# A change to a kernel

A Trainium2 kernel in raw Bass. Each change is traced through the code before it is run; then its result is given, and at the end why.

## The inputs

From the reference program:

~~~python
D_MODEL = 2048
BATCH = 1
SEQ = 256
DEPTH = 1
DEC_BATCH = 1
DEC_SEQ = 64
PAST_LEN = 256
CHUNK = 64
N_HEADS = 8
QK_NOPE = 128
ROPE_DIM = 64
V_DIM = 128
Q_LORA = 512
KV_LORA = 512
ATTN_W = N_HEADS * V_DIM
CONV_CH = D_MODEL - ATTN_W
D_MIX = ATTN_W + CONV_CH
CONV_W = 3
D_IN = Q_LORA + KV_LORA + ROPE_DIM + 3 * CONV_CH
IN_SPLITS = (Q_LORA, Q_LORA + KV_LORA, Q_LORA + KV_LORA + ROPE_DIM,
             Q_LORA + KV_LORA + ROPE_DIM + CONV_CH, Q_LORA + KV_LORA + ROPE_DIM + 2 * CONV_CH)
N_GROUPS = 4
EXPERTS_PER_GROUP = 8
N_EXPERTS = N_GROUPS * EXPERTS_PER_GROUP
TOP_K = 2
D_FF_EXPERT = 512
MOE_BLOCK = 128
QBLK = 128
ROPE_THETA = 10000.0
EPS = 1e-6
ATTN_SCALE = (QK_NOPE + ROPE_DIM) ** -0.5
kernel_name = 'hymba_mla_shortconv_hiermoe_stream_step'
~~~

The reference program's inputs, by name, type and shape:

~~~text
x_prompt: float32 [1, 256, 2048]
x_sample: float32 [1, 64, 2048]
cache_kv_latent: float32 [1, 1, 256, 512]
cache_k_rope: float32 [1, 1, 256, 64]
state_conv: float32 [1, 1, 2, 1024]
norm_mix: float32 [1, 2048]
w_in: float32 [1, 2048, 4160]
norm_q: float32 [1, 512]
w_uq: float32 [1, 512, 1536]
norm_kv: float32 [1, 512]
w_uk: float32 [1, 512, 8, 128]
w_uv: float32 [1, 512, 8, 128]
conv_w: float32 [1, 3, 1024]
norm_attn_out: float32 [1, 1024]
norm_conv_out: float32 [1, 1024]
w_o: float32 [1, 2048, 2048]
norm_ffn: float32 [1, 2048]
w_router_group: float32 [1, 2048, 4]
b_router_group: float32 [1, 4]
w_router_expert: float32 [1, 2048, 4, 8]
b_router_expert: float32 [1, 4, 8]
w_gate: float32 [1, 32, 2048, 512]
w_up: float32 [1, 32, 2048, 512]
w_down: float32 [1, 32, 512, 2048]
norm_final: float32 [2048]
~~~

## The kernel

This version passes the check below. Parts that the changes do not touch are left out, as marked.

~~~python
from contextlib import ExitStack
import concourse.bass as bass
from concourse import mybir
F32 = mybir.dt.float32
F32R = mybir.dt.float32r
I32 = mybir.dt.int32
U32 = mybir.dt.uint32
ALU = mybir.AluOpType
ACT = mybir.ActivationFunctionType
AX = mybir.AxisListType.X
P = 128
D = 2048
SEQ, DEC, PAST = 256, 64, 256
T = SEQ + DEC
TILES = ((0, 128), (128, 128), (256, 64))
CHUNK = 64
H = 8
NOPE, ROPE, VD = 128, 64, 128
# ... lines 19 to 22 left out
KC = D // P
# ... lines 24 to 34 left out
RB = 6
# ... lines 36 to 38 left out
C_ID, C_ROT, C_TRI, C_DUP, C_DROT = 0, 128, 256, 384, 512
C_FOLD, C_THR, C_IOTA, C_COS = 640, 704, 704 + MAXB, 704 + MAXB + P
C_SIN = C_COS + T
C_ALL = C_SIN + T
P_MIX, P_Q, P_KV, P_CONV, P_AO, P_CO, P_ST, P_FFN = 0, 16, 20, 24, 48, 56, 64, 80
P_ALL = 96
W_CQ, W_KV, W_KR, W_CONV, W_UV, W_PAIR, W_O = 0, 2, 4, 5, 17, 18, 22
W_END = 30
SPLIT_SLOTS = 4
def slot_of_item(n):
    return n % SPLIT_SLOTS if n < W_UV else (n - W_UV + 1) % (SPLIT_SLOTS - 1)
def projections():
    p = [(f"cq{m}", W_CQ + m // 2, P * (m % 2), P) for m in range(LC)]
    p += [(f"ckv{m}", W_KV + m // 2, P * (m % 2), P) for m in range(LC)]
    p += [("kr", W_KR, 0, ROPE)]
    for j in range(NCH // 2):
        p += [(f"{name}{2 * j + i}", W_CONV + 3 * j + k, P * i, P) for k, name in enumerate("ChB") for i in range(2)]
    return p
EARLY = ["wo0_0", "wo0_1"]
# ... lines 58 to 64 stand in the diff
        jobs += [(f"C{2 * j + k}", "act") for k in range(2)]
        if j == 0:
            jobs += [("krdup", "dve"), ("krrot", "dve")]
        jobs += [(f"h{2 * j + k}", "dve") for k in range(2)]
        jobs += [(f"B{2 * j + k}", "dve") for k in range(2)]
        if j == 0:
            jobs += [("okv0", "act"), ("okv1", "act"), ("okv2", "act"), ("okr", "act")]
    jobs += [(f"V{t}_{v}", "act") for t in range(5) for v in range(2)]
    jobs += [("ulast", "act")]
    def pair_jobs(p):
        return ([(f"qr{p}", "act")] + [(f"q{2 * p + i}", "act") for i in range(2)]
                + [(f"K{2 * p}_0", "dve"), (f"qrot{p}", "dve"), (f"K{2 * p}_1", "dve")]
                + [(f"K{2 * p + 1}_{s}", "dve") for s in range(2)])
    jobs += pair_jobs(0)
    for p in range(H // 2):
        jobs += [(f"S{2 * p + i}{s}", "act") for i in range(2) for s in "ab"]
        if p + 1 < H // 2:
            jobs += pair_jobs(p + 1)
        jobs += [(f"PT{2 * p + i}{s}", "dve") for i in range(2) for s in "ab"]
        jobs += [(f"PV{2 * p + i}", "act") for i in range(2)]
    for n in range(4):
        jobs += [(f"wo{n}_{i}", "dve") for i in range(3)]
# ... lines 87 to 90 left out
def trunk_layer_kernel(nc: bass.Bass, a):
    jobs = psum_jobs()
    job_index = {name: i for i, (name, _) in enumerate(jobs)}
    drain_count = {}
    for name, engine in jobs:
        drain_count[name] = 1 + sum(1 for n, e in jobs[:job_index[name]] if e == engine)
# ... lines 97 to 111 left out
    with ExitStack() as ctx:
        def sb(name, shape, dt=F32):
            return ctx.enter_context(nc.sbuf_tensor(name, shape, dt))
        def sem(name):
            return ctx.enter_context(nc.semaphore(name))
# ... lines 117 to 119 left out
        hreg = sb("hreg", [P, 3 * D])
# ... lines 121 to 125 left out
        w_lo = nc.alloc_sbuf_tensor_at("w_lo", [P, 2, KC, P], F32R, offset=parts_at + 4 * 2 * KC * P)
        xT_lo = nc.alloc_sbuf_tensor_at("xT_lo", [P, KC, T], F32R, offset=hreg_at)
        xT_hi = nc.alloc_sbuf_tensor_at("xT_hi", [P, KC, T], F32R, offset=hreg_at + 4 * 3 * D)
        mix = sb("mix", [P, KC, T])
        assert nc.sbuf_base == ring_at + 4 * (SLOTS * SLOT + 6 * D + KC * T)
# ... lines 131 to 133 left out
        const = sb("const", [P, C_ALL])
        par = sb("par", [P, P_ALL])
        ones = sb("ones", [P, P])
        work = sb("work", [P, 4960])
        small = sb("small", [P, 64])
        tables = sb("tables", [1, 4, NE], I32)
        ps = ctx.enter_context(nc.psum_tensor("ps", [P, 8, 512], F32))
        ident = const[:, C_ID:C_ID + P]
        cos, sin = const[:, C_COS:C_COS + T], const[:, C_SIN:C_SIN + T]
        xtile = hreg[:, :].rearrange("p (i d) -> p i d", i=3)
        mix_at = hreg_at + 4 * 6 * D
        o_hi = nc.alloc_sbuf_tensor_at("o_hi", [P, 4, 2, 512], F32R, offset=parts_at)
        o_lo = nc.alloc_sbuf_tensor_at("o_lo", [P, 4, 2, 512], F32R, offset=parts_at + 4 * SLOT)
        m_hi = nc.alloc_sbuf_tensor_at("m_hi", [P, KC, SEQ], F32R, offset=parts_at - 4 * SLOT)
# ... lines 148 to 154 stand in the diff
        ckrstage = work[:, 1024:1280].rearrange("p (i r) -> p i r", i=2)
        csb = work[:, 0:2 * T].rearrange("p (i t) -> p i t", i=2)
        UE = T + 4
        uext = work[:, 640:640 + NCH * UE].rearrange("p (c u) -> p c u", c=NCH)
        cv = work[:, 3232:3232 + UE - 2]
        sq = work[:, 3554:3554 + 2 * T].rearrange("p (i t) -> p i t", i=2)
        rs = work[:, 4194:4194 + T]
        rot_a = work[:, 4514:4514 + T]
        rot_b = mix[:, KC - 1, :]
# ... lines 164 to 166 left out
        xss, xsd, xrs = small[:, 32:35], small[:, 35:38], small[:, 38:41]
        okv = mflat[:, 0:3 * KL].rearrange("p (i l) -> p i l", i=3)
        okr = mflat[:, 1536:1536 + 3 * ROPE].rearrange("p (i r) -> p i r", i=3)
        oul = hreg[0:32, 5120:5120 + P]
        acc_conv, acc_att = hreg[:, 5248:5248 + T], hreg[:, 5568:5568 + T]
        par_rows = work[0:P_ALL, 1280:1280 + P]
        vals = hreg[:, 0:5 * CH].rearrange("p (k v) -> p k v", k=5)
# ... lines 174 to 225 left out
        xx = mflat[:, 2624:3136].rearrange("p (c j s) -> p c j s", c=4, j=4)
        gTx = mflat[:, 3136:3456]
        yx = mflat[:, 3456:3968]
        hTx = mflat[:, 3968:4096].rearrange("p (c s) -> p c s", c=4)
        gsbx = mflat[:, 4096:4608]
        eq, eqg, eqx = (work[:, 2560 + 192 * k:2752 + 192 * k].rearrange("p (i k s) -> p i k s", i=3, k=2) for k in range(3))
        pick, pickr, pickx, pickrx = (work[:, 3136 + 96 * k:3232 + 96 * k].rearrange("p (i s) -> p i s", i=3) for k in range(4))
        gpick, gpickx = (work[:, 3520 + 384 * k:3904 + 384 * k].rearrange("p (i s) -> p i s", i=3) for k in range(2))
# ... lines 234 to 246 stand in the diff
        kr_ready, conv_squared, heads_summed = sem("kr_ready"), sem("conv_squared"), sem("heads_summed")
        sq_summed, pool_step = sem("sq_summed"), sem("pool_step")
        ulast_ready = sem("ulast_ready")
        q_ready, max_ready, p_ready = sem("q_ready"), sem("max_ready"), sem("p_ready")
        wo_half_used = sem("wo_half_used")
        s_xagain, s_router, s_gffn, s_gfin = sem("s_xagain"), sem("s_router"), sem("s_gffn"), sem("s_gfin")
        hg_ready, h_squared, logits_full = sem("hg_ready"), sem("h_squared"), sem("logits_full")
        wr_scaled = sem("wr_scaled")
        hot_ready, route_in, route_act, route_pe = sem("hot_ready"), sem("route_in"), sem("route_act"), sem("route_pe")
        routed = sem("routed")
        dve_step = sem("dve_step")
        conv_summed = sem("conv_summed")
        gates_ready, x_gates = sem("gates_ready"), sem("x_gates")
        pick_ready, gathered, g_copied, transposed = sem("pick_ready"), sem("gathered"), sem("g_copied"), sem("transposed")
        xg_ready, weights_used, h_copied, folded = sem("xg_ready"), sem("weights_used"), sem("h_copied"), sem("folded")
        silu_ready, hT_ready, y_copied = sem("silu_ready"), sem("hT_ready"), sem("y_copied")
        gt_full, gt_copied, comb_full, comb_added = sem("gt_full"), sem("gt_copied"), sem("comb_full"), sem("comb_added")
        x_pick, x_gathered, x_copied, x_transposed = sem("x_pick"), sem("x_gathered"), sem("x_copied"), sem("x_transposed")
        x_ready, x_hcopied, x_folded = sem("x_ready"), sem("x_hcopied"), sem("x_folded")
        x_silu, x_hT, x_ycopied, extra_used = sem("x_silu"), sem("x_hT"), sem("x_ycopied"), [sem(f"extra_used{s}") for s in range(3)]
        x_gtfull, x_gtcopied, x_full, x_added = sem("x_gtfull"), sem("x_gtcopied"), sem("x_full"), sem("x_added")
        blk_step, x_step = sem("blk_step"), sem("x_step")
        fin_squared, fin_rooted, fin_ready = sem("fin_squared"), sem("fin_rooted"), sem("fin_ready")
        s_out, s_stage, s_final = sem("s_out"), sem("s_stage"), sem("s_final")
        xp, xs = a["x_prompt"][0], a["x_sample"][0]
        x_src = (xp[0:128, :], xp[128:256, :], xs)
# ... lines 273 to 277 left out
        def bank(name):
            return ps[:, bank_of[name], :]
        def full(name):
            return job_index[name] + 1
        def claim(pe, name):
            before = before_of[name]
            if before is not None:
                engine = dict(jobs)[before]
                pe.wait_ge(drained[engine], drain_count[before])
            return bank(name)
        def slot_count(n):
            return 32 * sum(1 for k in range(n + 1) if slot_of_item(k) == slot_of_item(n))
        def expert_count(s):
            return 16 + 32 * sum(1 for k in range(W_END) if slot_of_item(k) == s)
        def wslot(n):
            return ring[:, slot_of_item(n), :]
        def w_raw(u, half):
            _, n, col, width = splits[u]
            w = wslot(n)[:, 0:KC * (256 if width == P else width)].rearrange("p (c n) -> p c n", c=KC)
            return w[:, 8 * half:8 * half + 8, col:col + width]
        def o_raw(v):
            w = wslot(W_O + v // 4).rearrange("p (c n) -> p c n", c=8)
            return w[:, 2 * (v % 4):2 * (v % 4) + 2, :]
        def wait_pair_used(engine, v):
            if v % 8 == 7:
                engine.wait_ge(psum_full, full(f"wo{v // 8}_1"))
            else:
                engine.wait_ge(o_used, v + 1 - v // 8)
        def phase1_weights():
            def cols(n, first, count, last):
                v = wslot(n)[:, 0:KC * count].rearrange("p (c n) -> p c n", c=KC)
                return n, [(v[:, k:k + 8, :], w_in[:, k:k + 8, first:first + count]) for k in (0, 8)], last
            for m in range(2):
                yield cols(W_CQ + m, 256 * m, 256, f"cq{2 * m + 1}")
# ... lines 312 to 337 left out
        def late_loads(sp):
            sp.wait_ge(psum_full, full(f"K{H - 1}_1"))
            sp.dma_start(wr[:, :, 0:G], a["w_router_group"][0].rearrange("(c p) e -> p c e", p=P)).then_inc(s_router, 16)
            sp.dma_start(wr[:, :, G:G + NE],
                         a["w_router_expert"][0].rearrange("(c p) g e -> p c (g e)", p=P)).then_inc(s_router, 16)
            sp.dma_start(brow[:, 0:G], a["b_router_group"].to_broadcast([P, G])).then_inc(s_router, 16)
            sp.dma_start(brow[:, G:G + NE],
                         a["b_router_expert"].rearrange("a g e -> a (g e)").to_broadcast([P, NE])).then_inc(s_router, 16)
            sp.dma_start(gain, a["norm_ffn"].to_broadcast([P, D])).then_inc(s_gffn, 16)
            sp.wait_ge(psum_full, full(f"PV{H - 1}"))
            sp.wait_ge(s_stage, 64)
            sp.wait_ge(ssq_full, 4)
            for i, (t0, tn) in enumerate(TILES):
                sp.dma_start(xtile[0:tn, i, :], x_src[i]).then_inc(s_xagain, 16)
        used_by = {n: last for n, _, last in w1}
        item_before = {}
        holder = {s: None for s in range(SLOTS)}
        for n in range(W_END):
            item_before[n] = holder[slot_of_item(n)]
            holder[slot_of_item(n)] = n
        def wait_slot_free(sp, last):
            if last in split_index:
                sp.wait_ge(w_lo_ready, 2 * split_index[last] + 2)
            elif last.startswith("half"):
                sp.wait_ge(wo_half_used, int(last[4:]) + 1)
            else:
                sp.wait_ge(psum_full, full(last))
# ... lines 365 to 379 stand in the diff
                wait_slot_free(sp, used_by[holder[i]] if i < SPLIT_SLOTS - 1 else "wo3_2")
                src = rows_of(i // 2, a[("w_gate", "w_up", "w_down")[i // 2]][0, 0])
                sp.dma_start(ring[:, i, :], src[:, SLOT * (i % 2):SLOT * (i % 2 + 1)]).then_inc(slot_full[i], 16)
            sp.wait_ge(routed, 4)
            with sp.Fori(1, NE) as e:
                used = sp.value_load(tables[0:1, 3, bass.ds(e, 1)], min_val=1, max_val=65)
                for m in range(3):
                    sp.wait_ge(weights_used, e * 3 + (m + 1 - 3))
                    sp.wait_ge(extra_used[m], used)
                    w = a[("w_gate", "w_up", "w_down")[m]][0, bass.ds(e, 1)].rearrange("a b c -> (a b) c")
                    sp.dma_start(ring[:, 2 * m:2 * m + 2, :].rearrange("p s n -> p (s n)"), rows_of(m, w)).then_inc(slot_full[2 * m], 16)
            for i, (t0, tn) in enumerate(TILES):
                sp.wait_ge(fin_ready, i + 1)
                out = a["y_prompt"][0][t0:t0 + tn, :] if i < 2 else a["y_sample"][0]
                sp.dma_start(out, xtile[0:tn, i, :]).then_inc(s_final, 16)
            sp.wait_ge(s_final, 48)
            sp.wait_ge(s_out, 64)
            sp.wait_ge(s_stage, 64)
        @block.gpsimd
        def _(pool):
            pool.dma_start(par_rows[P_CO:P_CO + 8, :], a["norm_conv_out"].rearrange("a (c p) -> (a c) p", p=P)).then_inc(s_par_pool, 16)
            pool.dma_start(par_rows[P_CONV:P_CONV + 24, :],
# ... lines 402 to 407 stand in the diff
                               a["cache_k_rope"][0, 0].rearrange("(i p) r -> p i r", p=P)).then_inc(s_cache, 16)
            steps = [0]
            for which, (squares, last) in enumerate(((sq_q, "cq3"), (sq_kv, "ckv3"))):
                pool.wait_ge(drained["act"], drain_count[last])
                for m in range(1, LC):
                    ins = pool.tensor_tensor(squares[:, 0, :], squares[:, 0, :], squares[:, m, :], ALU.add)
                    if m < LC - 1:
# ... lines 415 to 418 left out
            pool.wait_ge(drained["act"], drain_count["okr"])
# ... lines 420 to 423 left out
            def running_sum(acc, count, ready, summed):
                for c in range(count):
                    ready(c)
                    src = sq[:, c % 2, :]
                    if c:
                        pool.wait_ge(summed, c)
                        ins = pool.tensor_tensor(acc, acc, src, ALU.add)
                    else:
                        ins = pool.tensor_copy(acc, src)
                    ins.then_inc(summed, 1)
            running_sum(acc_conv, NCH, lambda c: pool.wait_ge(conv_squared, c + 1), conv_summed)
            pool.wait_ge(drained["act"], drain_count["ulast"])
            for s, name in enumerate(("conv_prompt", "conv_sample")):
                for k in range(2):
                    r = 2 * s + k
                    pool.dma_start(a[name][0, 0, k:k + 1].rearrange("a (c p) -> (a c) p", p=P),
                                   hreg[8 * r:8 * r + 8, 5120:5120 + P]).then_inc(s_stage, 16)
            running_sum(acc_att, H, lambda h: pool.wait_ge(drained["act"], drain_count[f"PV{h}"]), heads_summed)
            pool.wait_ge(hg_ready, 12)
            pool.dma_start(gain, a["norm_final"].rearrange("(a d) -> a d", a=1).to_broadcast([P, D])).then_inc(s_gfin, 16)
        @block.tensor
# ... lines 445 to 463 stand in the diff
                width = splits[u][3]
# ... lines 465 to 472 stand in the diff
                    pe.matmul(out, hi, xT_lo[:, c, :], start=False, stop=False)
                    last = pe.matmul(out, lo, xT_hi[:, c, :], start=False, stop=c == KC - 1)
                last.then_inc(psum_full, 1)
            def sum_squares(summed, count, src, bank):
                pe.wait_ge(summed, count)
                pe.matmul(ps[:, bank, 0:T], ones[:, :], src, start=True, stop=True).then_inc(ssq_full, 1)
            for m in range(LC):
                project(f"cq{m}")
            for m in range(LC):
                project(f"ckv{m}")
                if m == 1:
                    pe.wait_ge(s_ones, 2)
                    sum_squares(sq_summed, 1, sq_q[:, 0, :], SSQ_BANK)
            project("kr")
            pe.wait_ge(s_cache, 48)
            for i in range(2):
                b = claim(pe, f"cc{i}")
                for c in range(LC):
                    last = pe.transpose(b[:, P * c:P * (c + 1)], cstage[:, i, P * c:P * (c + 1)], ident)
                last.then_inc(psum_full, 1)
            b = claim(pe, "ckr")
            for i in range(2):
                last = pe.transpose(b[:, P * i:P * (i + 1)], ckrstage[:, i, :], ident)
            last.then_inc(psum_full, 1)
            for j in range(NCH // 2):
# ... lines 498 to 503 stand in the diff
                        project(f"{name}{2 * j + i}")
                        if j == k == i == 0:
                            sum_squares(sq_summed, 2, sq_kv[:, 0, :], ACC_BANK)
                if j == 0:
                    pe.wait_ge(normed, 2 * LC)
                    for i, (t0, tn) in enumerate(TILES):
                        b = claim(pe, f"okv{i}")
                        for m in range(LC):
                            last = pe.transpose(b[0:tn, P * m:P * (m + 1)], ckv[:, m, t0:t0 + tn], ident)
                        last.then_inc(psum_full, 1)
                    pe.wait_ge(kr_ready, 1)
                    b = claim(pe, "okr")
                    for i, (t0, tn) in enumerate(TILES):
                        last = pe.transpose(b[0:tn, ROPE * i:ROPE * (i + 1)], krt[0:ROPE, t0:t0 + tn], ident[0:ROPE, 0:ROPE])
# ... lines 518 to 520 left out
            pe.wait_ge(drained["act"], drain_count["cc1"])
            for k, (k0, kn) in enumerate(KT):
                for v in range(2):
                    b = claim(pe, f"V{k}_{v}")
# ... lines 525 to 531 left out
            pe.transpose(claim(pe, "ulast")[0:32, 0:P], small[:, 0:32], ident).then_inc(psum_full, 1)
            def queries_and_keys(p):
# ... lines 534 to 547 left out
                for i in range(2):
                    for s, (k0, kn) in enumerate(((0, 256), (256, 320))):
# ... lines 550 to 553 left out
                        if i == s == 0:
                            pe.wait_ge(drained["act"], drain_count[f"qr{p}"])
                            pe.matmul(claim(pe, f"qrot{p}")[:, 0:T], const[:, C_ROT:C_ROT + P], qraw, start=True, stop=True).then_inc(psum_full, 1)
            def scores(h):
# ... lines 558 to 560 left out
                pe.wait_ge(drained["dve"], drain_count[f"K{h}_1"])
                pe.wait_ge(drained["act"], drain_count[f"q{h}"])
# ... lines 563 to 581 left out
            def attend(h):
                b, pt = claim(pe, f"PV{h}"), ptb[h % 2]
                pe.wait_ge(drained["dve"], drain_count[f"PT{h}b"])
# ... lines 585 to 594 left out
            pe.wait_ge(drained["act"], drain_count["ckr"])
            def output_pair(n, half, j0):
                b = [bank(f"wo{n}_{i}") for i in range(2)]
                v = 8 * n + 4 * half + j0 // 2
                if n == 0:
                    pe.wait_ge(m_lo_ready, NCH * half + j0 + 2)
                pe.wait_ge(o_lo_ready, v + 1)
                for j in (j0, j0 + 1):
                    c = 8 * (1 - half) + j
                    first, final = half == 0 and j == 0, half == 1 and j == 7
# ... lines 605 to 614 left out
            def output_third(n, half):
# ... lines 616 to 620 left out
                last.then_inc(psum_full if half else wo_half_used, 1)
# ... lines 622 to 637 left out
            def output(n):
# ... lines 639 to 642 left out
                for half in range(2):
                    wait_weights(W_O + 2 * n + half)
# ... lines 645 to 652 left out
            def router_transpose(n, i):
                tn = TILES[i][1]
                pe.wait_ge(drained["dve"], drain_count[f"wo{n}_{i}"])
# ... lines 656 to 660 left out
            def router_logits(n, i):
                tn = TILES[i][1]
                pe.wait_ge(drained["act"], drain_count[f"rt{n}_{i}"])
# ... lines 664 to 712 left out
            def matrix_full(m, e):
                pe.wait_ge(slot_full[2 * m], e * 16 + expert_count(2 * m))
                pe.wait_ge(slot_full[2 * m + 1], expert_count(2 * m + 1))
# ... lines 716 to 814 left out
            pe.wait_ge(g_copied, 1)
            gathered_T(gsb, 1, transposed)
            pe.wait_ge(routed, 4)
            expert(0, slice(0, 1), True)
            with pe.Fori(1, NE) as e:
                expert(e, bass.ds(e, 1), False)
        @block.scalar
# ... lines 822 to 827 stand in the diff
                act.dma_start(par_rows[first:first + n, :], src.rearrange("a (c p) -> (a c) p", p=P)).then_inc(s_par, 16)
            act.wait_ge(s_ones, 2)
# ... lines 830 to 855 stand in the diff
                for m in range(LC):
                    split_hi(split_index[f"{name}{m}"] + 2)
                    if name == "ckv" and m == 3:
                        act.wait_ge(ssq_full, 1)
                        root_of("q", ps[:, SSQ_BANK, 0:T], QL)
                    act.wait_ge(psum_full, full(f"{name}{m}"))
                    act.copy(dst[:, m, 0:T], bank(f"{name}{m}")[:, 0:T])
                    drain("", act.activation(sqd[:, m, :], bank(f"{name}{m}")[:, 0:T], ACT.Square))
            latent("cq", cq, sq_q)
            latent("ckv", ckv, sq_kv)
            split_hi(split_index["kr"] + 2)
            act.wait_ge(psum_full, full("kr"))
            drain("kr", act.copy(kraw, bank("kr")[0:ROPE, 0:T]))
            for i in range(2):
                act.wait_ge(psum_full, full(f"cc{i}"))
                drain("cc", act.copy(ckv[:, :, T + P * i:T + P * (i + 1)], bank(f"cc{i}").rearrange("p (c k) -> p c k", c=LC)))
            act.wait_ge(psum_full, full("ckr"))
            drain("ckr", act.copy(krt[:, T:T + 256], bank("ckr")[:, 0:256]))
            def conv_square(c):
                act.wait_ge(drained["dve"], drain_count[f"B{c}"])
                if c >= 2:
                    act.wait_ge(conv_summed, c - 1)
                act.activation(sq[:, c % 2, :], mix[:, 8 + c, :], ACT.Square).then_inc(conv_squared, 1)
            for j in range(NCH // 2):
                for i in range(2):
                    split_hi(split_index[f"C{2 * j + i}"] + 2)
                    act.wait_ge(psum_full, full(f"C{2 * j + i}"))
                    if j:
                        act.wait_ge(drained["dve"], drain_count[f"h{2 * (j - 1) + i}"])
                    drain("C", act.copy(csb[:, i, :], bank(f"C{2 * j + i}")[:, 0:T]))
# ... lines 886 to 894 left out
                if j == 0:
                    for i, (t0, tn) in enumerate(TILES):
                        act.wait_ge(psum_full, full(f"okv{i}"))
                        drain("okv", act.copy(okv[0:tn, i, :], bank(f"okv{i}")[0:tn, :]))
                    act.wait_ge(psum_full, full("okr"))
                    act.copy(okr[:, 0:2, :], bank("okr")[:, 0:2 * ROPE].rearrange("p (i r) -> p i r", i=2))
                    drain("okr", act.copy(okr[0:64, 2, :], bank("okr")[0:64, 2 * ROPE:3 * ROPE]))
            for k, (k0, kn) in enumerate(KT):
                for v in range(2):
                    act.wait_ge(psum_full, full(f"V{k}_{v}"))
                    drain("V", act.copy(vals[0:kn, k, 512 * v:512 * v + 512], bank(f"V{k}_{v}")[0:kn, :]))
# ... lines 906 to 911 left out
            act.wait_ge(psum_full, full("ulast"))
            drain("ulast", act.copy(oul, bank("ulast")[0:32, 0:P]))
            def queries(p):
                act.wait_ge(psum_full, full(f"qr{p}"))
                if p:
                    act.wait_ge(q_ready, p)
                drain("qr", act.copy(qraw, bank(f"qr{p}")[:, 0:T]))
                for i in range(2):
                    act.wait_ge(psum_full, full(f"q{2 * p + i}"))
                    drain("q", act.copy(qt[:, p % 2, i, :], bank(f"q{2 * p + i}")[:, 0:T]))
            def exps(h):
# ... lines 923 to 925 left out
                if h >= 2:
                    act.wait_ge(psum_full, full(f"PT{h - 2}b"))
                def e(out, src, r0, rn, col):
                    return act.activation(out, src, ACT.Exp, bias=nb_[i][r0:r0 + rn, col:col + 1], scale=SCALE,
                                          accum_out=sm[i][r0:r0 + rn, col:col + 1])
# ... lines 931 to 933 left out
                drain("Sa", e(pr[64:128, 128:384], a_[64:128, 128:384], 64, 64, 1))
                drain("Sb", e(pr[0:64, 384:704], b_[0:64, 0:320], 0, 64, 2))
            def head_out(h):
                if h == 0:
                    act.wait_ge(s_out, 64)
                act.wait_ge(psum_full, full(f"PV{h}"))
# ... lines 940 to 943 left out
                drain("PV", act.activation(sq[:, h % 2, :], b[:, 0:T], ACT.Square))
            def mix_hi(c):
                act.copy(m_hi[:, c, :], mix[:, c, 0:SEQ]).then_inc(m_hi_ready, 1)
            def w_o_hi(first, end):
                for v in range(first, end):
                    act.wait_ge(slot_full[slot_of_item(W_O + v // 4)], slot_count(W_O + v // 4))
                    if v >= 4:
                        wait_pair_used(act, v - 4)
                    act.copy(o_hi[:, v % 4], o_raw(v)).then_inc(o_hi_ready, 1)
# ... lines 953 to 974 left out
            def squares(n):
                for i, (t0, tn) in enumerate(TILES):
                    act.wait_ge(drained["dve"], drain_count[f"wo{n}_{i}"])
                    if n or i:
                        act.wait_ge(h_squared, 3 * n + i)
                    act.activation(junk[0:tn, :], xtile[0:tn, i, 512 * n:512 * n + 512], ACT.Square,
                                   accum_out=hss[0:tn, i, n:n + 1]).then_inc(h_squared, 1)
            def router_copies(n):
                for i, (t0, tn) in enumerate(TILES):
                    act.wait_ge(psum_full, full(f"rt{n}_{i}"))
# ... lines 985 to 987 left out
                    drain("rt", act.copy(rtb[u % 2][:, :, 0:tn], bank(f"rt{n}_{i}")[:, 0:4 * tn].rearrange("p (c t) -> p c t", c=4)))
# ... lines 989 to 996 left out
            act.activation(hsd, hsum, ACT.Sqrt, bias=eps_col[:, :], scale=1.0 / D).then_inc(route_act, 1)
# ... lines 998 to 1001 left out
            def copy_gathered(dst, bank, src_full, value, signal):
                act.wait_ge(src_full, value)
                act.copy(dst, ps[:, bank, :]).then_inc(signal, 1)
            def copy_xT(dst, bank, src_full, value, signal):
                act.wait_ge(src_full, value)
                act.copy(dst.rearrange("p c j s -> p (c j s)"), ps[:, bank, :]).then_inc(signal, 1)
            def copy_half(m, bank, signal):
                act.copy(hsb[m].rearrange("p c q -> p q c"), ps[:, bank, :].rearrange("p (q c) -> p q c", c=4)).then_inc(signal, 1)
            def silu(signal):
                act.activation(sil, ps[:, 3, 0:256].rearrange("p (c m s) -> p c m s", c=4, m=2)[:, :, 0, :], ACT.Silu).then_inc(signal, 1)
            def extra_blocks(e, at):
                count = act.value_load(tables[0:1, 1, at], min_val=1, max_val=MAXB)
                with act.If(count > 1):
                    before = act.value_load(tables[0:1, 0, at], min_val=0, max_val=64)
                    with act.Fori(1, count) as k:
# ... lines 1017 to 1025 left out
                        act.copy(gTx, ps[:, 0, 0:T]).then_inc(x_gtcopied, 1)
                        copy_xT(xx, 1, x_transposed, x + 1, x_ready)
                        act.wait_ge(extra_used[2], x + 1)
                        act.copy(yx, ps[:, 4, :]).then_inc(x_ycopied, 1)
# ... lines 1030 to 1033 left out
            def expert(e, first):
# ... lines 1035 to 1045 left out
                act.copy(gT, ps[:, 0, 0:T]).then_inc(gt_copied, 1)
                extra_blocks(e, slice(0, 1) if first else bass.ds(e, 1))
                act.wait_ge(weights_used, e * 3 + 3)
                act.copy(yb, ps[:, 4, :]).then_inc(y_copied, 1)
# ... lines 1050 to 1054 left out
            for i, (t0, tn) in enumerate(TILES):
                act.wait_ge(comb_added, 12 * NE + 4 * (i + 1))
                act.activation(r2[0:tn, D * i:D * (i + 1)], xtile[0:tn, i, :], ACT.Square, accum_out=xss[0:tn, i:i + 1]).then_inc(fin_squared, 1)
                act.wait_ge(fin_squared, i + 1)
                act.activation(xsd[0:tn, i:i + 1], xss[0:tn, i:i + 1], ACT.Sqrt, bias=eps_col[0:tn, :], scale=1.0 / D).then_inc(fin_rooted, 1)
        @block.vector
        def _(dve):
            step = [0]
            def link(ins):
                step[0] += 1
                ins.then_inc(dve_step, 1)
                dve.wait_ge(dve_step, step[0])
            def drain(name, ins):
                ins.then_inc(drained["dve"], 1)
            dve.memset(ones[:, :], 1.0).then_inc(s_ones, 1)
            dve.memset(eps_col, EPS).then_inc(s_ones, 1)
            def scale_x(i):
# ... lines 1072 to 1101 stand in the diff
                                      ALU.subtract).then_inc(w_lo_ready, 1)
            scale_x(0)
# ... lines 1104 to 1113 stand in the diff
                dve.wait_ge(rooted, which)
                link(dve.reciprocal(rs, rs))
                for m, dst in enumerate(chunks):
# ... lines 1117 to 1122 stand in the diff
                    link(dve.tensor_tensor(a_, plain, cos, ALU.mult))
                dve.wait_ge(psum_full, full(name))
                drain(name, dve.tensor_tensor(b_, swapped, sin, ALU.mult))
                dve.wait_ge(drained["dve"], drain_count[name])
                return dve.tensor_tensor(out, a_, b_, ALU.add)
            scale_chunks(1, [cq[:, m, :] for m in range(LC)], P_Q)
            split_lo(split_index["C0"])
            split_lo(split_index["C1"])
            rotate(krt[:, 0:T], bank("krdup")[:, 0:T], bank("krrot")[:, 0:T], rot_a, rot_b, "krrot").then_inc(kr_ready, 1)
            split_lo(split_index["h0"])
            scale_chunks(2, [ckv[:, m, 0:T] for m in range(LC)], P_KV)
            split_lo(split_index["h1"])
            link(dve.memset(uext[:, :, 0:2], 0.0))
            for k in range(2):
                link(dve.tensor_copy(uext[:, :, SEQ + 2 + k], par[:, P_ST + NCH * k:P_ST + NCH * (k + 1)]))
            def conv_input(c):
                dve.wait_ge(psum_full, full(f"h{c}"))
                dve.wait_ge(drained["act"], drain_count[f"C{c}"])
                b = bank(f"h{c}")
                link(dve.tensor_tensor(uext[:, c, 2:SEQ + 2], b[:, 0:SEQ], csb[:, c % 2, 0:SEQ], ALU.mult))
                drain("h", dve.tensor_tensor(uext[:, c, SEQ + 4:UE], b[:, SEQ:T], csb[:, c % 2, SEQ:T], ALU.mult))
                dve.wait_ge(drained["dve"], drain_count[f"h{c}"])
            def conv(c):
# ... lines 1146 to 1149 left out
                dve.wait_ge(psum_full, full(f"B{c}"))
                b = bank(f"B{c}")
                link(dve.tensor_tensor(mix[:, 8 + c, 0:SEQ], b[:, 0:SEQ], cv[:, 0:SEQ], ALU.mult))
                drain("B", dve.tensor_tensor(mix[:, 8 + c, SEQ:T], b[:, SEQ:T], cv[:, SEQ + 2:UE - 2], ALU.mult))
                dve.wait_ge(drained["dve"], drain_count[f"B{c}"])
# ... lines 1155 to 1173 left out
            def keys(p):
                for i in range(2):
                    for s, (k0, kn) in enumerate(((0, 256), (256, 320))):
                        name = f"K{2 * p + i}_{s}"
                        dve.wait_ge(psum_full, full(name))
                        drain(name, dve.tensor_copy(kt[:, p % 2, i, k0:k0 + kn], bank(name)[:, 0:kn]))
                        if i == s == 0:
                            dve.wait_ge(drained["act"], drain_count[f"qr{p}"])
                            rotate(qt[:, p % 2, 2, :], qraw, bank(f"qrot{p}")[:, 0:T], att_a, att_b, f"qrot{p}").then_inc(q_ready, 1)
            def mix_low(v):
                c = (v + NCH) % KC
                dve.wait_ge(m_hi_ready, v + 1)
                dve.tensor_tensor(m_lo[:, c, 0:SEQ], mix[:, c, 0:SEQ], m_hi[:, c, :].bitcast(F32), ALU.subtract).then_inc(m_lo_ready, 1)
            def w_o_low(first, end):
                for v in range(first, end):
                    dve.wait_ge(o_hi_ready, v + 1)
                    dve.tensor_tensor(o_lo[:, v % 4], o_raw(v), o_hi[:, v % 4].bitcast(F32), ALU.subtract).then_inc(o_lo_ready, 1)
            def maxima(h):
                i = h % 2
                a_, b_ = bank(f"S{h}a"), bank(f"S{h}b")
                dve.wait_ge(psum_full, full(f"S{h}b"))
# ... lines 1195 to 1198 left out
                dve.tensor_scalar(nb_[i], mx[i], -SCALE, None, ALU.mult).then_inc(max_ready, 1)
            def normalise(h):
                i, pr = h % 2, pb[h % 2]
                dve.wait_ge(drained["act"], drain_count[f"S{h}b"])
# ... lines 1203 to 1205 left out
                dve.tensor_scalar(pr[0:64, 384:704], pr[0:64, 384:704], sm[i][0:64, 2:3], None, ALU.mult).then_inc(p_ready, 1)
            def probs_T(h):
                pt = ptb[h % 2]
                dve.wait_ge(psum_full, full(f"PT{h}a"))
                drain("PTa", dve.tensor_copy(pt[:, 0:384], bank(f"PT{h}a")[:, 0:384]))
                dve.wait_ge(psum_full, full(f"PT{h}b"))
                dve.tensor_copy(pt[:, 384:512], bank(f"PT{h}b")[:, 0:128])
                drain("PTb", dve.tensor_copy(pt[0:64, 512:576], bank(f"PT{h}b")[0:64, 128:192]))
# ... lines 1214 to 1232 left out
            dve.wait_ge(psum_full, full(f"PV{H - 1}"))
            link(dve.memset(work[:, 1024:2560], 0.0))
            dve.wait_ge(s_router, 64)
            dve.tensor_tensor(wr, wr, par[:, P_FFN:P_FFN + KC].unsqueeze(2).to_broadcast([P, KC, G + NE]), ALU.mult).then_inc(wr_scaled, 1)
            dve.wait_ge(s_xagain, 48)
            dve.wait_ge(s_gffn, 16)
            for n in range(4):
                f = slice(512 * n, 512 * n + 512)
                w_o_low(8 * n + (3 if n else 8), min(8 * n + 11, 32))
                for i, (t0, tn) in enumerate(TILES):
                    name = f"wo{n}_{i}"
                    dve.wait_ge(psum_full, full(name))
                    h, b = xtile[0:tn, i, f], bank(name)
                    if i < 2:
                        drain(name, dve.tensor_tensor(h, b, h, ALU.add))
                    else:
                        link(dve.tensor_tensor(h, b[0:64, :], h, ALU.add))
                        drain(name, dve.tensor_tensor(h, b[64:128, :], h, ALU.add))
                    dve.wait_ge(drained["dve"], drain_count[name])
                    dve.tensor_tensor(xn[0:tn, i, :, 32 * n:32 * n + 32].rearrange("t c q -> t q c"),
                                      h.rearrange("t (q c) -> t q c", c=KC), gain[0:tn, f].rearrange("t (q c) -> t q c", c=KC),
                                      ALU.mult).then_inc(hg_ready, 1)
# ... lines 1255 to 1272 left out
            dve.tensor_tensor(gx, lg[:, :, 0:G], m8[:, :, 0:1].to_broadcast([P, 3, G]), ALU.subtract).then_inc(route_in, 1)
# ... lines 1274 to 1287 left out
            dve.tensor_tensor(dv, v8[:, :, 1], v8[:, :, 0], ALU.subtract).then_inc(route_in, 1)
# ... lines 1289 to 1313 left out
            def pick_tokens(link, eq, pick, pickr, signal):
                link(dve.tensor_tensor(pick, eq[:, :, 0, :], eq[:, :, 1, :], ALU.add))
                dve.tensor_tensor(pickr, pick, hrs.unsqueeze(2).to_broadcast([P, 3, B]), ALU.mult).then_inc(signal, 1)
# ... lines 1317 to 1327 left out
            def times_up(out, signal):
                dve.tensor_tensor(out, sil, ps[:, 3, 0:256].rearrange("p (c m s) -> p c m s", c=4, m=2)[:, :, 1, :],
                                  ALU.mult).then_inc(signal, 1)
# ... lines 1331 to 1365 left out
            dve.tensor_scalar(tables[0:1, 2, :], xincl[0:1, :], 12.0, 12.0, ALU.mult, ALU.add).then_inc(routed, 1)
# ... lines 1367 to 1405 left out
            for i, (t0, tn) in enumerate(TILES):
                dve.wait_ge(fin_rooted, i + 1)
                link(dve.reciprocal(xrs[0:tn, i:i + 1], xsd[0:tn, i:i + 1]))
                dve.scalar_tensor_tensor(xtile[0:tn, i, :], xtile[0:tn, i, :], xrs[0:tn, i:i + 1], gain[0:tn, :],
                                         ALU.mult, ALU.mult).then_inc(fin_ready, 1)
def shape_constants():
# ... lines 1412 to 1414 left out
    half = ROPE // 2
# ... lines 1416 to 1456 left out
~~~

## The check

Each version is built for the chip and then run in the instruction-level simulator with its race detector on. The run must end, and the outputs must be finite and agree with the reference within bounds. A version can fail by a data race, a semaphore race, a deadlock, NaN or inf, wrong values, a read of memory that it has not written, or a refusal by the build. The simulator fills memory that was never written with NaN and refuses most reads of bytes that still belong to an earlier tile.

## Change 1, to the kernel above

~~~diff
--- before.py
+++ after.py
@@ -58,7 +58,7 @@
 KT = ((0, 128), (128, 128), (256, 128), (384, 128), (512, 64))
 def psum_jobs():
     jobs = [("par", "act")]
-    jobs += [(f"xt{i}_{k}", "dve") for k in range(4) for i in range(3)]
+    jobs += [(f"xt{c}", "dve") for c in range(KC)]
     jobs += [(f"cq{m}", "act") for m in range(LC)] + [(f"ckv{m}", "act") for m in range(LC)]
     jobs += [("kr", "act"), ("cc0", "act"), ("cc1", "act"), ("ckr", "act")]
     for j in range(NCH // 2):
@@ -148,7 +148,6 @@
         m_lo = nc.alloc_sbuf_tensor_at("m_lo", [P, KC, T], F32R, offset=mix_at)
         mflat = mix[:, :, :].rearrange("p c t -> p (c t)")
         xnorm = [mflat[:, 0:D], mflat[:, D:2 * D], work[:, 1408:1408 + D]]
-        xT_raw = work[:, 3456:4480].rearrange("p (b c t) -> p b c t", b=2, c=4)
         sq_q = mix[:, 0:4, :]
         sq_kv = mix[:, 4:8, :]
         cstage = work[:, 0:2 * KL].rearrange("p (i l) -> p i l", i=2)
@@ -234,13 +233,13 @@
         placeg = work[:, 4288:4294].rearrange("p (i k) -> p i k", i=3)
         m_hi_ready, m_lo_ready = sem("m_hi_ready"), sem("m_lo_ready")
         o_hi_ready, o_lo_ready, o_used = sem("o_hi_ready"), sem("o_lo_ready"), sem("o_used")
-        s_const, s_par, s_par_pool, s_cache = sem("s_const"), sem("s_par"), sem("s_par_pool"), sem("s_cache")
+        s_ident, s_const, s_par, s_par_pool, s_cache = sem("s_ident"), sem("s_const"), sem("s_par"), sem("s_par_pool"), sem("s_cache")
         s_x = [sem(f"s_x{i}") for i in range(3)]
         slot_full = [sem(f"slot_full{i}") for i in range(SLOTS)]
         psum_full = sem("psum_full")
         drained = {"act": sem("drained_act"), "dve": sem("drained_dve")}
         s_ones = sem("s_ones")
-        xT_hi_ready, xT_lo_ready = sem("xT_hi_ready"), sem("xT_lo_ready")
+        xT_hi_ready = sem("xT_hi_ready")
         w_hi_ready, w_lo_ready = sem("w_hi_ready"), sem("w_lo_ready")
         x_squared, x_rooted, x_scaled = sem("x_squared"), sem("x_rooted"), sem("x_scaled")
         ssq_full, rooted, normed = sem("ssq_full"), sem("rooted"), sem("normed")
@@ -365,15 +364,15 @@
         block = ctx.enter_context(nc.Block())
         @block.sync
         def _(sp):
-            sp.dma_start(xtile[:, 0, :], x_src[0]).then_inc(s_x[0], 16)
-            sp.dma_start(xtile[:, 1, :], x_src[1]).then_inc(s_x[1], 16)
-            sp.dma_start(xtile[0:64, 2, :], x_src[2]).then_inc(s_x[2], 16)
-            sp.dma_start(const[:, :], a["const"]).then_inc(s_const, 16)
+            for i, (t0, tn) in enumerate(TILES):
+                sp.dma_start(xnorm[i][0:tn, :], x_src[i]).then_inc(s_x[i], 16)
             for n, parts, _ in w1:
                 if item_before[n] is not None:
                     wait_slot_free(sp, used_by[item_before[n]])
                 for dst, src in parts:
                     sp.dma_start(dst, src).then_inc(slot_full[slot_of_item(n)], 16)
+                if n == W_CQ:
+                    sp.dma_start(const[:, P:C_ALL], a["const"][:, P:C_ALL]).then_inc(s_const, 16)
                 if n == W_O + 2:
                     late_loads(sp)
             for i in (2, 0, 1, 3, 4, 5):
@@ -402,6 +401,7 @@
                            a["conv_w"][0].rearrange("j (c p) -> (j c) p", p=P)).then_inc(s_par_pool, 16)
             pool.dma_start(par_rows[P_ST:P_ST + 16, :],
                            a["state_conv"][0, 0].rearrange("j (c p) -> (j c) p", p=P)).then_inc(s_par_pool, 16)
+            pool.wait_ge(s_x[2], 16)
             pool.dma_start(cstage, a["cache_kv_latent"][0, 0].rearrange("(i p) l -> p i l", p=P)).then_inc(s_cache, 16)
             for k in range(2):
                 pool.dma_start(ckrstage[:, :, ROPE * k:ROPE * (k + 1)],
@@ -445,19 +445,26 @@
         def _(pe):
             def wait_weights(n):
                 pe.wait_ge(slot_full[slot_of_item(n)], slot_count(n))
-            pe.wait_ge(s_const, 16)
+            pe.wait_ge(s_ident, 16)
             pe.wait_ge(s_par, 16 * 5)
             pe.wait_ge(s_par_pool, 16 * 3)
             pe.transpose(claim(pe, "par")[:, 0:P_ALL], par_rows, ident[0:P_ALL, 0:P_ALL]).then_inc(psum_full, 1)
-            for k in range(4):
-                for i, (t0, tn) in enumerate(TILES):
-                    if k == 0:
-                        pe.wait_ge(x_scaled, i + 1)
-                    b = claim(pe, f"xt{i}_{k}")
-                    for c in range(4):
-                        f = P * (4 * k + c)
-                        last = pe.transpose(b[:, c * tn:(c + 1) * tn], xnorm[i][0:tn, f:f + P], ident[0:tn, 0:tn])
-                    last.then_inc(psum_full, 1)
+            def token_tile_T(c, i):
+                t0, tn = TILES[i]
+                return pe.transpose(bank(f"xt{c}")[:, t0:t0 + tn], xnorm[i][0:tn, P * c:P * (c + 1)], ident[0:tn, 0:tn])
+            for i in range(2):
+                pe.wait_ge(x_scaled, i + 1)
+                for c in range(RB):
+                    if i == 0:
+                        claim(pe, f"xt{c}")
+                    token_tile_T(c, i)
+            pe.wait_ge(x_scaled, 3)
+            for c in range(KC):
+                if c >= RB:
+                    claim(pe, f"xt{c}")
+                    token_tile_T(c, 0)
+                    token_tile_T(c, 1)
+                token_tile_T(c, 2).then_inc(psum_full, 1)
             def project(name):
                 b = claim(pe, name)
                 u = split_index[name]
@@ -465,8 +472,8 @@
                 for c in range(KC):
                     if c % 8 == 0:
                         pe.wait_ge(w_lo_ready, 2 * u + 1 + c // 8)
-                    if u == 0 and c % 4 == 0:
-                        pe.wait_ge(xT_lo_ready, 3 * (c // 4) + 3)
+                    if u == 0:
+                        pe.wait_ge(drained["dve"], drain_count[f"xt{c}"])
                     hi, lo = w_hi[:, u % 2, c, 0:width], w_lo[:, u % 2, c, 0:width]
                     out = b[0:width, 0:T]
                     pe.matmul(out, hi, xT_hi[:, c, :], start=c == 0, stop=False)
@@ -498,6 +505,7 @@
                 for k, name in enumerate("ChB"):
                     if j == 0 and name == "h":
                         pe.wait_ge(drained["act"], drain_count["kr"])
+                        pe.wait_ge(s_const, 16)
                         for rope, col in (("krdup", C_DUP), ("krrot", C_DROT)):
                             pe.matmul(claim(pe, rope)[:, 0:T], const[0:ROPE, col:col + P], kraw, start=True, stop=True).then_inc(psum_full, 1)
                     for i in range(2):
@@ -822,6 +830,7 @@
         def _(act):
             def drain(name, ins):
                 ins.then_inc(drained["act"], 1)
+            act.dma_start(ident, a["const"][:, C_ID:C_ID + P]).then_inc(s_ident, 16)
             loads = ((P_MIX, a["norm_mix"], 16), (P_Q, a["norm_q"], 4), (P_KV, a["norm_kv"], 4),
                      (P_AO, a["norm_attn_out"], 8), (P_FFN, a["norm_ffn"], 16))
             for first, src, n in loads:
@@ -830,26 +839,28 @@
             act.activation(small[:, 63:64], eps_col, ACT.Sqrt)
             for i, (t0, tn) in enumerate(TILES):
                 act.wait_ge(s_x[i], 16)
-                act.activation(xnorm[i][0:tn, :], xtile[0:tn, i, :], ACT.Square, accum_out=xss[0:tn, i:i + 1]).then_inc(x_squared, 1)
+                act.activation(hreg[0:tn, 0:D], xnorm[i][0:tn, :], ACT.Square, accum_out=xss[0:tn, i:i + 1]).then_inc(x_squared, 1)
                 act.wait_ge(x_squared, i + 1)
                 act.activation(xsd[0:tn, i:i + 1], xss[0:tn, i:i + 1], ACT.Sqrt, bias=eps_col[0:tn, :], scale=1.0 / D).then_inc(x_rooted, 1)
             act.wait_ge(psum_full, full("par"))
             drain("par", act.copy(par[:, :], bank("par")[:, 0:P_ALL]))
-            def split_hi(u):
+            def split_hi(u, halves=(0, 1)):
                 if u >= len(splits):
                     return
                 _, n, _, width = splits[u]
-                act.wait_ge(slot_full[slot_of_item(n)], slot_count(n))
+                act.wait_ge(slot_full[slot_of_item(n)], slot_count(n) if u or 1 in halves else 16)
                 if u >= 2:
                     act.wait_ge(psum_full, full(splits[u - 2][0]))
-                for half in range(2):
+                for half in halves:
                     act.copy(w_hi[:, u % 2, 8 * half:8 * half + 8, 0:width], w_raw(u, half)).then_inc(w_hi_ready, 1)
-            for k in range(4):
-                for i, (t0, tn) in enumerate(TILES):
-                    act.wait_ge(drained["dve"], drain_count[f"xt{i}_{k}"])
-                    act.copy(xT_hi[:, 4 * k:4 * k + 4, t0:t0 + tn], xT_raw[:, (3 * k + i) % 2, :, 0:tn]).then_inc(xT_hi_ready, 1)
-                if k in (1, 3):
-                    split_hi(k // 2)
+            for c in range(KC):
+                if c == 4:
+                    split_hi(0, (0,))
+                if c == 10:
+                    split_hi(0, (1,))
+                act.wait_ge(psum_full, full(f"xt{c}"))
+                act.activation(xT_hi[:, c, :], bank(f"xt{c}")[:, 0:T], ACT.Copy, scale=par[:, P_MIX + c:P_MIX + c + 1]).then_inc(xT_hi_ready, 1)
+            split_hi(1)
             def root_of(which, src, width):
                 act.activation(rs, src, ACT.Sqrt, bias=eps_col[:, :], scale=1.0 / width).then_inc(rooted, 1)
             def latent(name, dst, sqd):
@@ -1072,30 +1083,18 @@
                 tn = TILES[i][1]
                 dve.wait_ge(x_rooted, i + 1)
                 link(dve.reciprocal(xrs[0:tn, i:i + 1], xsd[0:tn, i:i + 1]))
-                dve.tensor_scalar(xnorm[i][0:tn, :], xtile[0:tn, i, :], xrs[0:tn, i:i + 1], None, ALU.mult).then_inc(x_scaled, 1)
-            def xT_low(v):
-                k, i = v // 3, v % 3
-                t0, tn = TILES[i]
-                dve.wait_ge(xT_hi_ready, v + 1)
-                dve.tensor_tensor(xT_lo[:, 4 * k:4 * k + 4, t0:t0 + tn], xT_raw[:, v % 2, :, 0:tn],
-                                  xT_hi[:, 4 * k:4 * k + 4, t0:t0 + tn].bitcast(F32), ALU.subtract).then_inc(xT_lo_ready, 1)
-            def xT_jobs(first, end):
-                for v in range(first, end):
-                    k, i = v // 3, v % 3
-                    tn = TILES[i][1]
-                    if v >= 2:
-                        dve.wait_ge(xT_lo_ready, v - 1)
-                    dve.wait_ge(psum_full, full(f"xt{i}_{k}"))
-                    drain("xt", dve.tensor_tensor(
-                        xT_raw[:, v % 2, :, 0:tn], bank(f"xt{i}_{k}")[:, 0:4 * tn].rearrange("p (c t) -> p c t", c=4),
-                        par[:, P_MIX + 4 * k:P_MIX + 4 * k + 4].unsqueeze(2).to_broadcast([P, 4, tn]), ALU.mult))
-                    if v:
-                        xT_low(v - 1)
-            def split_lo(u):
+                dve.tensor_scalar(xnorm[i][0:tn, :], xnorm[i][0:tn, :], xrs[0:tn, i:i + 1], None, ALU.mult).then_inc(x_scaled, 1)
+            def xT_low(c):
+                dve.wait_ge(psum_full, full(f"xt{c}"))
+                dve.wait_ge(xT_hi_ready, c + 1)
+                drain("xt", dve.scalar_tensor_tensor(
+                    xT_lo[:, c, :], bank(f"xt{c}")[:, 0:T], par[:, P_MIX + c:P_MIX + c + 1],
+                    xT_hi[:, c, :].bitcast(F32), ALU.mult, ALU.subtract))
+            def split_lo(u, halves=(0, 1)):
                 if u >= len(splits):
                     return
                 width = splits[u][3]
-                for half in range(2):
+                for half in halves:
                     dve.wait_ge(w_hi_ready, 2 * u + half + 1)
                     f = slice(8 * half, 8 * half + 8)
                     dve.tensor_tensor(w_lo[:, u % 2, f, 0:width], w_raw(u, half), w_hi[:, u % 2, f, 0:width].bitcast(F32),
@@ -1104,10 +1103,12 @@
             scale_x(1)
             scale_x(2)
             dve.wait_ge(drained["act"], drain_count["par"])
-            xT_jobs(0, 6)
-            split_lo(0)
-            xT_jobs(6, 12)
-            xT_low(11)
+            for c in range(KC):
+                if c == 5:
+                    split_lo(0, (0,))
+                if c == 11:
+                    split_lo(0, (1,))
+                xT_low(c)
             for u in range(1, split_index["kr"] + 1):
                 split_lo(u)
             def scale_chunks(which, chunks, gains):
@@ -1117,6 +1118,7 @@
                     dve.scalar_tensor_tensor(dst, dst, par[:, gains + m:gains + m + 1], rs, ALU.mult, ALU.mult).then_inc(normed, 1)
             def rotate(out, plain, swapped, a_, b_, name):
                 if name == "krrot":
+                    dve.wait_ge(s_const, 16)
                     dve.wait_ge(psum_full, full("krdup"))
                     drain("krdup", dve.tensor_tensor(a_, plain, cos, ALU.mult))
                 else:
~~~

### Trace

1. The hunks, in diff order.
 - `psum_jobs`: 12 jobs `xt{i}_{k}` become 16 jobs `xt{c}`, all drained by "dve".
 - `xT_raw` (work 3456:4480) goes away.
 - Semaphore `s_ident` is new and `xT_lo_ready` is removed.
 - SP loads x into `xnorm[i]` instead of `xtile`. `const[:, P:C_ALL]` is loaded after item 0, on `s_const`.
 - Pool waits `s_x[2]` before `cstage`.
 - PE waits `s_ident` first. Transposes fill bank `xt{c}` with T columns from three token tiles. `project` waits on `drained["dve"]` per chunk. PE waits `s_const` before `krdup`.
 - ACT issues the `ident` DMA. Its squares write junk to `hreg[0:tn, 0:D]`. `split_hi` takes `halves`, and `xT_hi` comes from PSUM with a scale.
 - DVE scales `xnorm` in place. `xT_low(c)` reads PSUM, `split_lo` takes `halves`, and `rotate` waits `s_const`.

2. Job counts. "par" is job 0, so `full("par")` = 1, `full("xt0")` = 2, `full("xt15")` = 17 and `full("cq0")` = 18. PE raises `psum_full` once for par, then once per `token_tile_T(c, 2)` in order of c, which matches. `drain_count["xt{c}"]` = c+1, and DVE drains once per `xT_low`. The counts agree.

3. Banks. `bank_of` and `before_of` are left out; with RB = 6, rotation by job index is what the loop suggests. PE claims xt0..xt5 at i = 0. If xt5 reuses par's bank, it waits for ACT's par copy, which follows ACT's three squares and roots; none of these needs a transpose. Is a bank overwritten while ACT still reads it? xt6's claim waits for the drain of xt0, and DVE issued that drain's instruction after `dve.wait_ge(xT_hi_ready, c + 1)`, so ACT's read is over. ACT and DVE reads of one bank are serialised by that same wait. For c = 15 the claim waits for xt9, by the same chain.

4. Transposes into one bank. Columns 0:128, 128:256 and 256:320 are disjoint, and nothing accumulates there. The Trainium skill's PSUM page says a clear of the written bits leaves the data intact, so earlier columns survive. All of 0:T is written before the increment.

5. Input buffers. `xnorm[0]` and `xnorm[1]` are mflat 0:4096 inside mix's 16*320 = 5120. `xnorm[2]` is work 1408:3456. `par_rows` ends at 1408 and `cstage` plus `ckrstage` end at 1280, so none of the initial DMAs overlap. Each tile has its own `s_x[i]`, waited by ACT before it reads. DVE's in-place scaling waits `x_rooted`, which follows ACT's wait on `x_squared`, so the square's read has completed.

6. Junk squares. All three write `hreg[:, 0:2048]`. ACT waits `x_squared` i+1 between them, so the writes are ordered. `xT_lo` also starts at `hreg_at`; DVE writes it only after `x_rooted` 3 and `xT_hi_ready` 1, hence after the last square. `xT_hi` starts at word 6144 and is clear of the junk.

7. Later writers of mix and work. `sq_q` is mflat 0:1280, written after `full("cq0")`, which PE reaches after all transposes. `csb` and `uext` writes follow later projection work. No early overwrite appears.

8. Operands. `act.activation(..., ACT.Copy, scale=par[...])` takes a [P,1] scale and an SBUF output. `scalar_tensor_tensor` has one PSUM tensor, one SBUF tensor and one pointer scalar; both SBUF operands start at partition 0. `par` is ready on ACT after its own par drain: is ACT's own read of `par` covered by a wait? The first `xT_hi` waits `full("xt0")` = 2. PE had by then executed the claims of xt0..xt5, which includes the par drain if rotation holds as in step 3. DVE waits for that drain explicitly.

9. Constants. PE reads `ident` after `s_ident` 16, in its own DMA on its own semaphore. `C_DUP`, `C_DROT` and the later `C_ROT` follow PE's `s_const` 16. `cos` and `sin` on DVE follow its `s_const` wait in `rotate`; attention rotations come later on the same queue. Left-out readers of const cannot be checked.

10. Deadlock check at the half splits. ACT does half 0 before chunk 4 and half 1 before chunk 10. DVE waits `w_hi_ready` 1 at c = 5 and 2 at c = 11, by which time both ACT copies precede the `xT_hi` values DVE has already waited for. PE's xt10 needs only the drain of xt4. SP issues item 0 with no prior wait. No cycle forms.

11. `project("cq0")` waits `w_lo_ready` 1 at c = 0, 2 at c = 8 and `drained["dve"]` c+1 for each chunk. `xT_hi` is covered because DVE waited for it. Later projections follow in PE order.

12. The first half's wait. `cols` makes two parts per item, `for k in (0, 8)`, and SP issues both back to back: `sp.dma_start(dst, src).then_inc(slot_full[slot_of_item(n)], 16)`. For item 0 both go to `slot_full[0]`, which runs 0 to 32. Before the change every consumer waited `slot_count(0)` = 32, the full total. Now `split_hi(0, (0,))` has u = 0 and no 1 in halves, so it waits `slot_full[0]` >= 16 and reads `w_raw(0, 0)`, chunks 0..7.

13. Can 16 be reached without the first DMA complete? Nothing separates the two DMAs: SP does not wait between them. The Trainium skill's DMA page says a DMA's 16 is made of per-engine increments that finish independently, and that two DMAs in flight sharing one semaphore let the later one's early completions fill the earlier one's count. For example, 15 engines of part 0 plus one of part 1 give 16 while part 0 still misses one engine's partitions. Is it closed by the shared SP queue? No: completion is not FIFO per issuing engine on that page. Is it closed by time, since ACT reaches this wait after xt3? Time is not an ordering, and no earlier ACT wait covers `slot_full[0]`.

14. Comparison with other waits. `s_par` is waited at 80 of 80, `s_cache` at 48, `s_router` at 64, `s_xagain` at 48, and x uses three semaphores. Printed waits on concurrent DMAs take the full total or a dedicated semaphore; only the new literal 16 is partial. Half 1 waits 32, which is sound. DVE's `split_lo(0, (0,))` reads the same raw weights through `w_hi_ready` 1 and inherits the weakness.

15. Ranking. The transposes, banks, buffers and constants hold by the lines traced. The partial wait on `slot_full[0]` can be met by increments from either of two unordered DMAs, and that is a property of the program on every schedule, whether or not the values come out right. The unordered read of `w_raw(0, 0)` is its consequence. The race detector is expected to report it as a semaphore race at `split_hi(0, (0,))`.

Verdict before the run: it fails with a semaphore race (chance of passing: 12 in 100).

### Result

The version failed with a semaphore race.

~~~text
SemaphoreRace: Activation (I-3918) waits for semaphore $113 slot_full0 >= 16, which can be met by SP (I-63) (incremented it to 16) and also by SP (I-64) (incremented it to 32): on hardware the wait may pass after either.
~~~

## Trying a fix

Steps 12 and 13 found it: I-63 and I-64 are item 0's two parts on `slot_full[0]`, and `split_hi(0, (0,))` waits 16 between them. The repair must order the second part after the first; waiting on SP leaves every count unchanged, unlike a new semaphore.

~~~diff
--- before.py
+++ after.py
@@ -370,5 +370,7 @@
                 if item_before[n] is not None:
                     wait_slot_free(sp, used_by[item_before[n]])
-                for dst, src in parts:
+                for half, (dst, src) in enumerate(parts):
+                    if n == W_CQ and half:
+                        sp.wait_ge(slot_full[slot_of_item(n)], 16)
                     sp.dma_start(dst, src).then_inc(slot_full[slot_of_item(n)], 16)
                 if n == W_CQ:
~~~

SP issues the second part only after the first part's full 16, so every increment beyond 16 is ordered after those the ACT wait counts. The total stays 32, and `slot_count` and `expert_count` hold. The first part depends on nothing, so no deadlock arises. The remaining risk is a second fault hidden by this one, chiefly a left-out reader of `const` or of the reused `hreg`, `mix` and `work` areas. Chance of passing: 83 in 100.

The patched version passed the check.

The run confirms that the wait for 16 has one source once SP waits 16 on `slot_full[0]` between item 0's parts; the patched version was not run on a chip. The fault is cured, with more order than needed: the overlap of the two transfers is lost, and the load of `const[:, P:C_ALL]` and later items queue behind that wait. The early half split stays. The sentence before the run that the repair must order the second part after the first is too strict: a semaphore for the first part alone, with the counts on `slot_full[0]` adjusted to match, would also give the wait one source.

## Why change 1 failed

The deciding rule is in the Trainium skill's DMA page and agrees with the message: completion is not FIFO per issuing engine, and two DMAs in flight on one semaphore can fill each other's count. The passing kernel was protected because it waited for `slot_count(0)`, the full total, which only both transfers together can reach. A chip running the failing version could therefore split weights that have not fully landed. How often that would happen is not run.

The trace in hindsight. The verdict before the run was right, and by the real cause; steps 12 and 13 decided it, and both hold. Recounted: `full("cq0")` = 1 + 16 + 1 = 18; at c = 5 DVE has already waited `xT_hi_ready` 5, and at c = 11 it has waited 11. Steps 3 and 8, and the remark on xt10 in step 10, rested on a guess that `bank_of` rotates by job index over `RB` = 6, and step 9 left other readers of `const` open. The patched version's pass makes faults there unlikely in the simulator.

To carry over. When a wait asks for less than the total that several DMAs add to one semaphore, check each increment that the wait does not count. It is safe if it is ordered after the wait, or after the increments that the wait counted. If it is ordered after neither, it can supply the count and the wait does not identify the first transfer, even when one queue issued both.
